# A change to a kernel

A Trainium2 kernel in raw Bass for eight cores. Each change is traced through the code before it is run; then its result is given, and at the end why.

## The inputs

From the reference program:

~~~python
D_MODEL = 1024
BATCH = 4
SEQ = 4096
DEPTH = 1
PLE_DIM = 256
HEAD_DIM = 64
DILATED_CFG = ((128, 1), (512, 4), (2048, 16))
N_GROUPS = 3
HEADS_PER_GROUP = 8
ATT_HEADS = N_GROUPS * HEADS_PER_GROUP
ATT_QKV = ATT_HEADS * HEAD_DIM
ATT_OUT = HEADS_PER_GROUP * HEAD_DIM
ROT_DIM = HEAD_DIM // 4
ROPE_THETA = 500000.0
GLA_HEADS = 4
GLA_DK = 128
GLA_DV = 256
GLA_KEY = GLA_HEADS * GLA_DK
GLA_VAL = GLA_HEADS * GLA_DV
GLA_GATE_RANK = 16
GLA_TAU = 16.0
GLA_CHUNK = 64
EPS = 1e-6
IN_SPLITS = (ATT_QKV, ATT_QKV, ATT_QKV, ATT_OUT,
             GLA_KEY, GLA_KEY, GLA_VAL, GLA_GATE_RANK, GLA_VAL,
             D_MODEL, D_MODEL)
IN_COLS = sum(IN_SPLITS)
def setup_inputs(seed: int = 0) -> dict:
    key = jax.random.key(seed)
    ks = jax.random.split(key, 18)
    f32 = jnp.float32
    def nrm(k, shape, fan_in):
        return jax.random.normal(k, shape, f32) * (fan_in ** -0.5)
    def gain(k, shape):
        return 1.0 + 0.1 * jax.random.normal(k, shape, f32)
    return {
        "x": jax.random.normal(ks[0], (BATCH, SEQ, D_MODEL), f32),
        "p": jax.random.normal(ks[1], (DEPTH, BATCH, SEQ, PLE_DIM), f32),
        "positions": jnp.broadcast_to(jnp.arange(SEQ, dtype=jnp.int32), (BATCH, SEQ)),
        "norm_g": gain(ks[2], (DEPTH, D_MODEL)),
        "w_in": nrm(ks[3], (DEPTH, D_MODEL, IN_COLS), D_MODEL),
        "qk_norm_q": gain(ks[4], (DEPTH, HEAD_DIM)),
        "qk_norm_k": gain(ks[5], (DEPTH, HEAD_DIM)),
        "gla_gate_w2": nrm(ks[6], (DEPTH, GLA_GATE_RANK, GLA_KEY), GLA_GATE_RANK),
        "gla_gate_b": 0.1 * jax.random.normal(ks[7], (DEPTH, GLA_KEY), f32),
        "gla_norm_g": gain(ks[8], (DEPTH, GLA_DV)),
        "w_att_proj": nrm(ks[9], (DEPTH, ATT_OUT, D_MODEL), ATT_OUT),
        "w_gla_proj": nrm(ks[10], (DEPTH, GLA_VAL, D_MODEL), GLA_VAL),
        "w_out": nrm(ks[11], (DEPTH, D_MODEL, D_MODEL), D_MODEL),
        "ple_norm_g": gain(ks[12], (DEPTH, D_MODEL)),
        "w_ple_gate": nrm(ks[13], (DEPTH, D_MODEL, D_MODEL), D_MODEL),
        "w_ple": nrm(ks[14], (DEPTH, PLE_DIM, D_MODEL), PLE_DIM),
    }
~~~

## The kernel

This version passes the check below. Parts that the changes do not touch are left out, as marked.

~~~python
import numpy as np
import ml_dtypes
import concourse.bass as bass
import concourse.mybir as mybir
from concourse.bass_utils import run_bass_kernel_spmd
F32 = mybir.dt.float32
BF16 = mybir.dt.bfloat16
I32 = mybir.dt.int32
AF = mybir.ActivationFunctionType
ALU = mybir.AluOpType
AX = mybir.AxisListType
NPBF = ml_dtypes.bfloat16
D = 1024
T = 2048
NT = T // 128
EPS = 1e-6
# ... lines 17 to 37 left out
        self.d, self.gidx, self.r, self.B, self.halo = d, gidx, r, B, halo
# ... lines 39 to 41 left out
        self.J = B - 16 // d
        self.kt, self.vt, self.qt = tile, tile + 1, tile + 2
        self.prev_halo = False
def _schedule():
    blocks, NB = _blocks()
# ... lines 47 to 49 left out
        for (r, B, halo, bid) in blocks[d]:
# ... lines 51 to 58 left out
    return groups, NB
GRP, NB = _schedule()
# ... lines 61 to 85 stand in the diff
        cols = ((0, C_QA + gi * 512, 512), (512, C_KA + gi * 512, 512), (1024, C_VA + gi * 512, 512))
# ... lines 87 to 91 left out
class Memory:
    def __init__(self, nc):
        self.nc = nc
        self.count = 0
        self.dram(nc)
        self.sbuf()
        self.banks = [nc.alloc_psum_tensor("bank%d" % i, [128, 512], F32).ap() for i in range(8)]
        self.bankb = [b.bitcast(BF16) for b in self.banks]
    def dram(self, nc):
        def din(name, shape, dt):
            return nc.dram_tensor(name, list(shape), dt, kind="ExternalInput").ap()
        self.xs = din("xs", [4096, D], F32)
# ... lines 104 to 107 left out
        self.trif_d = din("trif", [128, 128], F32)
        self.ng_d = din("ng", [128, 8], F32)
# ... lines 110 to 115 stand in the diff
        self.w_pa = din("w_pa", [512, D], F32)
        self.w_pb = din("w_pb", [D, D], F32)
# ... lines 118 to 121 left out
        self.scr = {4: nc.dram_tensor("scr4", [T, 520], BF16, kind="Internal").ap(),
                    16: nc.dram_tensor("scr16", [T, 520], BF16, kind="Internal").ap()}
    def alloc(self, name, shape, dt):
        nbytes = int(np.prod(shape[1:])) * (4 if dt in (F32, I32) else 2)
        off = (self.top + 63) // 64 * 64
        self.top = off + nbytes
        assert self.top <= 229344, ("SBUF overflow", self.top)
        self.count += 1
        return self.nc.alloc_sbuf_tensor_at("%s_%d" % (name, self.count), list(shape), dt, offset=off).ap()
    def ring(self, name, n, shape, dt):
        return [self.alloc(name, shape, dt) for _ in range(n)]
    def sbuf(self):
        self.top = 16512
        self.cbf = self.alloc("cbf", [128, 13 * 128], BF16)
        self.ident = self.cbf[:, 0:128]
# ... lines 137 to 141 left out
        self.pngT = self.alloc("pngT", [128, 8], F32)
        self.gqb = self.alloc("gqb", [128, 64], F32)
# ... lines 144 to 159 stand in the diff
        self.sbuf_final(XBASE, X3)
# ... lines 161 to 167 stand in the diff
        self.posi = self.alloc("posi", [128, NB], I32)
        self.posf = self.alloc("posf", [128, NB], F32)
        self.ang = self.alloc("ang", [128, NB, 8], F32)
# ... lines 171 to 196 stand in the diff
        X3 = self.top
        self.stg3 = self.ring("stg", 2, [128, 1024], F32)
        gb, vb = self.wbuf[1], self.wbuf[0]
# ... lines 200 to 222 left out
        self.top = base
# ... lines 224 to 229 left out
        self.top = base
# ... lines 231 to 235 left out
        self.top = X3
# ... lines 237 to 239 left out
    def sbuf_final(self, base, limit):
        self.top = base
# ... lines 242 to 251 left out
        assert self.top <= limit
    def hsrc(self, L0, n, step, c):
# ... lines 254 to 265 stand in the diff
    "z_in0", "z_in1", "z_in2", "z_cast", "z_ps", "sz", "z_out",
# ... lines 267 to 269 left out
)
# ... lines 271 to 277 stand in the diff
    sp_norm(nc, m, s)
    sp_attention(nc, m, s)
    for c in range(8):
        if c >= 2:
            sp.wait_ge(s["wv_cast"], c - 1)
        elif c == 0:
            sp.wait_ge(s["ua"], 16)
        sp.dma_start(out=m.stg3[c % 2], in_=m.w_in[c * 128:(c + 1) * 128, C_VG:C_VG + 1024]).then_inc(
            s["wv_in%d" % (c % 2)], 16)
    sp_z(nc, m, s)
    sp_merge(nc, m, s)
    sp_final(nc, m, s)
# ... lines 290 to 298 stand in the diff
        if j + 2 < 32:
# ... lines 300 to 306 left out
def sp_attention(nc, m, s):
    sp = nc.sync
    sp.wait_ge(s["xn"], 32)
# ... lines 310 to 326 stand in the diff
            row0 = (512 * c.J + c.r) if c.d == 4 else c.r
            sp.dma_start(out=m.scr[c.d][row0:row0 + 127 * c.d + 1:c.d, :],
                         in_=m.ost[c.m % 3].rearrange("p b e -> p (b e)")).then_inc(s["st_out%d" % (c.m % 3)], 16)
# ... lines 330 to 338 left out
    sp = nc.sync
    for k, (which, c) in enumerate(Z_STEPS):
# ... lines 341 to 348 left out
        sp.dma_start(out=m.stgz[k % 3][:, 0:w], in_=m.w_in[c * 128:(c + 1) * 128, c0:c0 + w]).then_inc(
            s["z_in%d" % (k % 3)], 16)
# ... lines 351 to 370 left out
def sp_merge(nc, m, s):
    sp = nc.sync
    srcs = ((m.w_pa, 4), (m.w_in[:, C_GA:C_GA + 1024], 8), (m.w_pb, 8), (m.w_in[:, C_GB:C_GB + 1024], 8))
    for k, step in enumerate(MERGE_STEPS):
# ... lines 375 to 382 left out
        st = m.stg4[k % 4]
# ... lines 384 to 389 left out
        else:
            src = {"Wo": m.w_out, "Wpg": m.w_pg, "Wpl": m.w_ple}[step[1]]
# ... lines 392 to 395 left out
def sp_final(nc, m, s):
    sp = nc.sync
# ... lines 398 to 401 left out
        sp.dma_start(out=m.stg5[k % 3], in_=m.pT_d[c * 128:(c + 1) * 128, h * 1024:(h + 1) * 1024]).then_inc(
            s["f_in%d" % (k % 3)], 16)
    for J in range(NT):
        if J >= 3:
            sp.wait_ge(s["x1"], 2 * (J - 2))
# ... lines 407 to 413 stand in the diff
    pe_z(nc, m, s)
# ... lines 415 to 420 left out
def pe_norm(nc, m, s):
    pe = nc.tensor
    for j in range(32):
# ... lines 424 to 426 left out
        pv = m.bankb[j % 4][:, 0:1024].rearrange("p (c t) -> p c t", t=128)
# ... lines 428 to 430 left out
def pe_attention(nc, m, s):
# ... lines 432 to 444 stand in the diff
            pe.wait_ge(s["kT"], b.n)
        if b.m >= 1:
# ... lines 447 to 462 stand in the diff
        kT, pkT, qT = m.kT[b.n % 5], m.kT[(b.n - 1) % 5], m.qT[b.m % 4]
        xb, yb = m.banks[4], m.banks[5]
        if st == 0:
            pe.wait_ge(s["kT"], b.n + 1)
            pe.wait_ge(s["qT"], b.m + 1)
# ... lines 468 to 471 left out
        for pi in range(2):
            hp = 2 * st + pi
            for kk, kt in ((0, pkT), (1, kT)):
                reg = slice((2 * pi + kk) * 128, (2 * pi + kk + 1) * 128)
                end = pi == 1 and kk == 1
                pe.matmul(xb[:, reg], lhsT=kt[0:64, hp, :], rhs=qT[0:64, hp, :], start=False, stop=end,
                          skip_group_check=True)
# ... lines 479 to 539 stand in the diff
    pe.wait_ge(s["wv_cast"], 8)
    pe.wait_ge(s["s_zero"], 5)
    pe.wait_ge(s["ua"], 16)
    pe.wait_ge(s["ex"], 192)
    pe.wait_ge(s["qT"], 48)
    def gate_a(j):
# ... lines 546 to 549 left out
        for c in range(8):
            mm = pe.matmul(m.banks[3][0:16, 0:128], lhsT=m.Wgl[:, c, :], rhs=m.hsrc(j * 128, 128, 1, c),
# ... lines 552 to 559 left out
        pe.matmul(m.banks[5], lhsT=m.glr[j % 3], rhs=m.w2aug, start=True, stop=True).then_inc(s["lgt_ps"], 1)
# ... lines 561 to 593 left out
        for half in range(2):
# ... lines 595 to 667 left out
    for k, (tg, which, fc) in enumerate(Z_TILES):
# ... lines 669 to 675 left out
def pe_merge(nc, m, s):
    pe = nc.tensor
    pe.wait_ge(s["z_out"], 48)
    for it in range(32):
# ... lines 680 to 685 left out
        B = [m.banks[(4 * it + k) % 8] for k in range(4)]
        for p, (poff, src, nk, goff) in enumerate(((0, m.uaT, 4, 4), (12, m.ubT, 8, 20))):
# ... lines 688 to 700 left out
def pe_final(nc, m, s):
# ... lines 702 to 706 left out
        for half in range(2):
# ... lines 708 to 713 left out
    def transposes(J):
        pe.wait_ge(s["xm"], J + 1)
        if J >= 1:
            pe.wait_ge(s["xnT"], J)
        tv = m.bankb[2].rearrange("p (c t) -> p c t", t=128)
        for c in range(8):
            t = pe.transpose(out=tv[:, c, :], in_=m.xn5[J % 3][:, c * 128:(c + 1) * 128], identity=m.ident)
        t.then_inc(s["f_tr"], 1)
    def gate(J):
        for half in range(2):
# ... lines 724 to 730 left out
        for half in range(2):
            if J >= 1:
                pe.wait_ge(s["sg5"], 2 * (J - 1) + half + 1)
            for c in range(8):
                mm = pe.matmul(m.banks[5 + half], lhsT=m.xnT[J % 2][:, c, :],
                               rhs=m.Wpg[:, c, half * 512:(half + 1) * 512], start=(c == 0), stop=(c == 7))
            mm.then_inc(s["pg_mm"], 1)
    out_proj(0)
    for J in range(NT):
        if J + 1 < NT:
            out_proj(J + 1)
        transposes(J)
# ... lines 743 to 749 stand in the diff
    act_norm(nc, m, s)
# ... lines 751 to 755 left out
def act_norm(nc, m, s):
# ... lines 757 to 766 stand in the diff
    stats(1)
    for j in range(32):
        if j + 2 < 32:
            stats(j + 2)
        if j % 2 == 0:
            act.wait_ge(s["x_tr"], j + 1)
            dst = (m.hTh if j < 16 else m.hTo)[:, :, (j % 16) * 128:(j % 16 + 1) * 128]
            pv = m.bankb[j % 4][:, 0:1024].rearrange("p (c t) -> p c t", t=128)
            act.activation(out=dst, in_=pv, func=AF.Copy).then_inc(s["hT_act"], 1)
def act_attention(nc, m, s):
    act = nc.scalar
    act.wait_ge(s["xn"], 32)
    act.wait_ge(s["x_tr"], 32)
    act.wait_ge(s["w1_cast"], 24)
# ... lines 781 to 836 stand in the diff
                continue
            buf, o, c0, w, cc = steps[k]
# ... lines 839 to 849 stand in the diff
    act.wait_ge(s["ua"], 16)
    act.wait_ge(s["ua_tr"], 16)
# ... lines 852 to 859 stand in the diff
            act.wait_ge(s["lgt_ps"], j - 2)
        act.activation(out=m.glr[j % 3][0:16, :], in_=m.banks[3][0:16, 0:128], func=AF.Copy).then_inc(s["glr"], 1)
# ... lines 862 to 883 left out
        for half in range(2):
# ... lines 885 to 894 left out
        J = j - 16
# ... lines 896 to 982 left out
        col = m.ss5[:, J:J + 1]
# ... lines 984 to 990 left out
    for J in range(NT):
# ... lines 992 to 998 left out
        for half in range(2):
# ... lines 1000 to 1004 left out
def dve_program(nc, m, s):
# ... lines 1006 to 1029 left out
    dve_gla(nc, m, s)
# ... lines 1031 to 1039 stand in the diff
        v.reciprocal(out=col, in_=col).then_inc(s["x_rec"], 1)
# ... lines 1041 to 1047 stand in the diff
        v.tensor_scalar(out=m.wbuf[0][:, c, o:o + w], in0=m.stg1[k % 3][:, 0:w], scalar1=m.ngT[:, c:c + 1], scalar2=None,
                        op0=ALU.mult).then_inc(s["w1_cast"], 1)
# ... lines 1050 to 1055 stand in the diff
            v.wait_ge(s["x_tr"], j + 1)
            dst = (m.hTh if j < 16 else m.hTo)[:, :, (j % 16) * 128:(j % 16 + 1) * 128]
            pv = m.bankb[j % 4][:, 0:1024].rearrange("p (c t) -> p c t", t=128)
            v.tensor_copy(out=dst, in_=pv).then_inc(s["hT_dve"], 1)
        if 1 <= j <= 24:
# ... lines 1061 to 1160 stand in the diff
                        op0=ALU.mult).then_inc(s["wv_cast"], 1)
# ... lines 1162 to 1203 left out
        J = j - 16
# ... lines 1205 to 1244 left out
    for k, (which, c) in enumerate(Z_STEPS):
# ... lines 1246 to 1249 left out
    for k, (tg, which, fc) in enumerate(Z_TILES):
# ... lines 1251 to 1286 left out
def dve_final(nc, m, s):
# ... lines 1288 to 1296 left out
        for half in range(2):
# ... lines 1298 to 1306 left out
    def normalise(J):
        col = m.ss5[:, J:J + 1]
        v.wait_ge(s["f_root"], J + 1)
        v.reciprocal(out=col, in_=col).then_inc(s["f_rec"], 1)
        v.wait_ge(s["f_rec"], J + 1)
        if J >= 3:
            v.wait_ge(s["f_tr"], J - 2)
        v.tensor_scalar(out=m.xn5[J % 3], in0=m.x1[J % 3], scalar1=col, scalar2=None, op0=ALU.mult).then_inc(s["xm"], 1)
    residual(0)
    normalise(0)
    for J in range(NT):
# ... lines 1318 to 1320 left out
        for half in range(2):
# ... lines 1322 to 1329 left out
            v.tensor_tensor(out=m.o5[J % 2][:, hc], in0=sg, in1=m.x1[J % 3][:, hc], op=ALU.add).then_inc(s["of"], 1)
def pool_program(nc, m, s):
    pool = nc.gpsimd
    pool.wait_ge(s["xn"], 32)
# ... lines 1334 to 1352 stand in the diff
    pool.wait_ge(s["out_st0"], 128)
# ... lines 1354 to 1364 left out
def _host_consts(hf):
    p = np.arange(128)
    kp, qp = p[:, None], p[None, :]
    ident = np.eye(128, dtype=np.float32)
    m_prev = np.where(kp >= qp, 0.0, NEG).astype(np.float32)
    m_cur = np.where(kp <= qp, 0.0, NEG).astype(np.float32)
    m_halo = m_prev if hf == 1 else np.full((128, 128), NEG, np.float32)
    tri = (kp <= qp).astype(np.float32)
# ... lines 1373 to 1378 stand in the diff
    blocks, NB = _blocks()
    half = 8
    inv = np.power(np.float32(500000.0), -np.arange(half, dtype=np.float32) * np.float32(2.0) / np.float32(16)).astype(np.float32)
    invf = np.ascontiguousarray(np.broadcast_to(inv[None, :], (128, 8))).astype(np.float32)
    w2aug = np.zeros((32, 512), np.float32)
    w2aug[0:16] = gla_gate_w2[0]
    w2aug[16] = gla_gate_b[0]
    shared = {
        "invf": invf,
        "ng": np.ascontiguousarray(norm_g[0].reshape(8, 128).T),
# ... lines 1389 to 1394 stand in the diff
        "w_pb": np.ascontiguousarray(w_gla_proj[0]), "w_out": np.ascontiguousarray(w_out[0]),
        "w_pg": np.ascontiguousarray(w_ple_gate[0]), "w_ple": np.ascontiguousarray(w_ple[0]),
    }
    in_maps = []
    for core in range(8):
        b, hf = core // 2, core % 2
        cbf, tri = _host_consts(hf)
        xs = np.zeros((4096, D), np.float32)
# ... lines 1403 to 1430 left out
~~~

## The check

Each version is built for the chip and then run in the instruction-level simulator with its race detector on. The run must end, and the outputs must be finite and agree with the reference within bounds. A version can fail by a data race, a semaphore race, a deadlock, NaN or inf, wrong values, a read of memory that it has not written, or a refusal by the build. The simulator fills memory that was never written with NaN and refuses most reads of bytes that still belong to an earlier tile.

## Change 1, to the kernel above

~~~diff
--- before.py
+++ after.py
@@ -61,25 +61,24 @@
 ALLB = [b for g in GRP for b in g]
 NTILE = ALLB[-1].qt + 1
 OWN_THROUGH = [sum(1 for b in ALLB[:i + 1] if not b.halo) for i in range(NB)]
-TILE_SEQ = []
+FREED_BY = {}
 for _b in ALLB:
-    TILE_SEQ.append((_b.n, "k"))
+    FREED_BY[_b.kt] = ("k_free", _b.n + 1)
+    FREED_BY[_b.vt] = ("v_free", _b.n + 1)
     if not _b.halo:
-        TILE_SEQ.append((_b.n, "q"))
-NORM_K = {}
-NORM_Q = {}
-for _w, (_n, _what) in enumerate(TILE_SEQ):
-    (NORM_K if _what == "k" else NORM_Q)[_n] = _w
+        FREED_BY[_b.qt] = ("q_free", _b.m + 1)
+TILE_DONE = [FREED_BY[_t] for _b in ALLB for _t in ([_b.kt] if _b.halo else [_b.kt, _b.qt])]
 def n_iter(g):
     return len(GRP[g]) + 3
 def iterations():
     for g in range(3):
         L = GRP[g]
-        for i in range(n_iter(g)):
+        for i in range(n_iter(g) + (1 if g == 2 else 0)):
             a = L[i] if i < len(L) else None
             b = L[i - 2] if 0 <= i - 2 < len(L) else None
             c = L[i - 3] if 0 <= i - 3 < len(L) and not L[i - 3].halo else None
-            yield g, i, a, b, c
+            e = L[i - 4] if 0 <= i - 4 < len(L) and g == 2 and not L[i - 4].halo else None
+            yield g, i, a, b, c, e
 def group_steps(g):
     if g < 2:
         gi = GROUPS[g + 1][1]
@@ -110,6 +109,7 @@
         self.png_d = din("png", [128, 8], F32)
         self.gq_d = din("gqb", [128, 64], F32)
         self.gk_d = din("gkb", [128, 64], F32)
+        self.gqk_d = din("gqk", [128, 2], F32)
         self.gn_d = din("gnb", [128, 256], F32)
         self.w2_d = din("w2aug", [32, 512], F32)
         self.w_in = din("w_in", [D, 10256], F32)
@@ -144,16 +144,19 @@
         self.gkb = self.alloc("gkb", [128, 64], F32)
         self.gnb = self.alloc("gnb", [128, 256], F32)
         self.w2aug = self.alloc("w2aug", [32, 512], F32)
-        self.cosT = self.alloc("cosT", [128, NB, 8], F32)
-        self.sinT = self.alloc("sinT", [128, NB, 8], F32)
+        self.gqk = self.alloc("gqk", [128, 2], F32)
+        self.gprod = self.alloc("gprod", [128, 1], F32)
         self.hTo = self.alloc("hTo", [128, 8, T], BF16)
         self.hTh = self.alloc("hTh", [128, 8, T], BF16)
         self.uaT = self.alloc("uaT", [128, 4, T], BF16)
         XBASE = self.top
         self.wbuf = self.ring("wbuf", 2, [128, 8, 1536], BF16)
         XW = self.top
-        self.sbuf_norm(XW)
-        self.sbuf_attention(XW)
+        self.cosg = self.alloc("cosg", [128, NB, 2, 16], F32)
+        self.sing = self.alloc("sing", [128, NB, 2, 16], F32)
+        XA = self.top
+        self.sbuf_norm(XA)
+        self.sbuf_attention(XA)
         X3 = self.sbuf_gla(XW)
         self.sbuf_z(XBASE)
         self.sbuf_merge(XBASE, XW, X3)
@@ -161,7 +164,7 @@
     def sbuf_norm(self, base):
         self.top = base
         self.stg1 = self.ring("stg", 3, [128, 512], F32)
-        self.xt = self.ring("xt", 8, [128, D], F32)
+        self.xt = self.ring("xt", 6, [128, D], F32)
         self.xn = self.ring("xn", 4, [128, D], BF16)
         self.junk = self.alloc("junk", [128, D], BF16)
         self.ss1 = self.alloc("ss", [128, 32], F32)
@@ -171,26 +174,27 @@
         self.angr = self.ring("angr", 2, [128, NB, 8], F32)
         self.invt = self.alloc("invt", [128, 8], F32)
         self.kf = self.alloc("kf", [128, NB, 8], F32)
+        self.sinT = self.alloc("sinT", [128, NB, 8], F32)
+        self.cosT = self.alloc("cosT", [128, NB, 8], F32)
     def sbuf_attention(self, base):
         self.top = base
         self.stg2 = self.ring("stg", 4, [128, 512], F32)
         self.ost = self.ring("ost", 3, [128, 2, 260], BF16)
-        self.nat4 = self.ring("nat", 5, [128, 2, 260], BF16)
-        self.nat16 = self.ring("nat", 5, [128, 2, 260], BF16)
+        self.nat4 = self.ring("nat", 3, [128, 2, 260], BF16)
+        self.nat16 = self.ring("nat", 3, [128, 2, 260], BF16)
         self.sqs = self.ring("sqs", 2, [128, 512], F32)
-        self.ssq = self.ring("ssq", 4, [128, 8], F32)
-        self.raw = self.ring("raw", 4, [128, 8, 64], F32)
-        self.t16 = self.ring("tr", 2, [128, 8, 16], F32)
-        self.rtmp = self.ring("rtmp", 2, [128, 4, 8, 8], F32)
-        self.qn = self.ring("qn", 3, [128, 8, 64], BF16)
-        self.kn = self.ring("kn", 3, [128, 8, 64], BF16)
+        self.ssq = self.ring("ssq", 2, [128, 8], F32)
+        self.rs = self.ring("rs", 2, [128, 8], F32)
+        self.t16 = self.ring("tr", 2, [128, 2, 8, 16], F32)
+        self.rt1 = self.alloc("rt1", [128, 2, 8, 16], F32)
+        self.rt2 = self.alloc("rt2", [128, 2, 8, 16], F32)
+        self.kqn = self.ring("kqn", 3, [128, 2, 8, 64], BF16)
         self.qT = self.ring("qT", 4, [128, 4, 128], BF16)
         self.kT = self.ring("kT", 5, [128, 4, 128], BF16)
         self.V = self.ring("V", 7, [128, 8, 65], BF16)
         self.PT = self.ring("PT", 4, [128, 512], BF16)
-        self.pmA = self.alloc("pmA", [128, 2, 260], F32)
-        self.rl = self.alloc("rl", [128, 8], F32)
-        self.uab = self.alloc("uab", [128, 8, 64], BF16)
+        self.rl = self.ring("rl", 2, [128, 4], F32)
+        self.uab = self.ring("uab", 2, [128, 8, 64], BF16)
     def sbuf_gla(self, base):
         self.top = base
         self.ubT = self.alloc("ubT", [128, 8, T], BF16)
@@ -254,12 +258,12 @@
         src, s = (self.hTh, L0) if L0 < T else (self.hTo, L0 - T)
         return src[:, c, s:s + (n - 1) * step + 1:step]
 SIGNALS = (
-    "const_in", "pos_in", "x_in0", "x_in1", "x_in2", "x_in3", "x_in4", "x_in5", "x_in6", "x_in7",
+    "const_in", "pos_in", "x_in0", "x_in1", "x_in2", "x_in3", "x_in4", "x_in5",
     "w1_in0", "w1_in1", "w1_in2", "w2_in0", "w2_in1", "w2_in2", "w2_in3",
     "posf", "ang", "angstep", "angle", "table", "x_sq", "x_root", "x_rec", "xn", "x_tr", "hT_act", "hT_dve", "w1_cast",
-    "v_one", "proj", "proj_out", "sq", "ssq", "ln", "rs", "nrm", "g16", "gain", "rot4", "on", "tr", "kT", "qT",
-    "scores", "ex", "pv", "pvA_out", "pvB_out", "pvB1_out", "pm", "rl", "uab", "ua_tr", "ua", "w2_cast",
-    "st_out0", "st_out1", "st_out2", "nat_in0", "nat_in1", "nat_in2", "nat_in3", "nat_in4",
+    "v_one", "k_mm", "v_mm", "q_mm", "k_free", "v_free", "q_free", "sqk", "sqq", "ssq", "rs", "kn", "qn", "rt1", "rt2",
+    "gtab", "rot", "tr", "kT", "qT", "scores", "ex", "pv", "pvA_out", "pvB_out", "rl", "uab", "ua_tr", "ua", "w2_cast", "gprod",
+    "st_out0", "st_out1", "st_out2", "nat_in0", "nat_in1", "nat_in2",
     "wv_in0", "wv_in1", "wv_cast", "s_zero", "glr_ps", "glr", "lgt_ps", "ef", "sp", "lgh", "lgl", "k_ps", "q_ps",
     "cum_ps", "ek", "eq", "v_ps", "vg", "ktT", "qtT", "kt_ps", "ktk", "att_ps", "am", "o_ps", "kv_ps", "stmp", "Sb", "Sf",
     "osq", "oln", "ors", "ubb", "ub_ps", "ubT",
@@ -271,7 +275,7 @@
 def sp_program(nc, m, s):
     sp = nc.sync
     for dst, src in ((m.cbf, m.cbf_d), (m.trif, m.trif_d), (m.ngT, m.ng_d), (m.pngT, m.png_d), (m.gqb, m.gq_d),
-                     (m.gkb, m.gk_d), (m.gnb, m.gn_d), (m.w2aug, m.w2_d)):
+                     (m.gkb, m.gk_d), (m.gqk, m.gqk_d), (m.gnb, m.gn_d), (m.w2aug, m.w2_d)):
         sp.dma_start(out=dst, in_=src).then_inc(s["const_in"], 16)
     sp.dma_start(out=m.posi, in_=m.posb).then_inc(s["pos_in"], 16)
     sp.dma_start(out=m.invt, in_=m.invf).then_inc(s["pos_in"], 16)
@@ -290,9 +294,9 @@
 def sp_norm(nc, m, s):
     sp = nc.sync
     def x_load(j):
-        if j >= 8:
-            sp.wait_ge(s["xn"], j - 7)
-        sp.dma_start(out=m.xt[j % 8], in_=m.xs[j * 128:(j + 1) * 128, :]).then_inc(s["x_in%d" % (j % 8)], 16)
+        if j >= 6:
+            sp.wait_ge(s["xn"], j - 5)
+        sp.dma_start(out=m.xt[j % 6], in_=m.xs[j * 128:(j + 1) * 128, :]).then_inc(s["x_in%d" % (j % 6)], 16)
     x_load(0)
     x_load(1)
     for j in range(32):
@@ -310,17 +314,17 @@
     sp.wait_ge(s["w1_cast"], 24)
     sp.wait_ge(s["x_tr"], 32)
     step = 0
-    for g, i, a, b, c in iterations():
+    for g, i, a, b, c, e in iterations():
         steps = group_steps(g)
-        if a is not None and a.d == 1 and not a.halo:
-            if a.J == 0:
+        if b is not None and b.d == 1 and not b.halo:
+            if b.J == 0:
                 for k in range(3):
                     sp.wait_ge(s["st_out%d" % k], 16 * len(range(k, 32, 3)))
-            if a.J >= 5:
-                sp.wait_ge(s["pm"], a.J - 4)
+            if b.J >= 3:
+                sp.wait_ge(s["pv"], 4 * (32 + b.J - 3) + 4)
             for nat, dd in ((m.nat4, 4), (m.nat16, 16)):
-                sp.dma_start(out=nat[a.J % 5].rearrange("p b e -> p (b e)"),
-                             in_=m.scr[dd][a.J * 128:(a.J + 1) * 128, :]).then_inc(s["nat_in%d" % (a.J % 5)], 16)
+                sp.dma_start(out=nat[b.J % 3].rearrange("p b e -> p (b e)"),
+                             in_=m.scr[dd][b.J * 128:(b.J + 1) * 128, :]).then_inc(s["nat_in%d" % (b.J % 3)], 16)
         if c is not None and c.d != 1:
             sp.wait_ge(s["pvA_out"], c.m + 1)
             sp.wait_ge(s["pvB_out"], c.m + 1)
@@ -407,7 +411,7 @@
         sp.dma_start(out=m.xt5[J % 3], in_=m.xs[T + J * 128:T + (J + 1) * 128, :]).then_inc(s["xr_in%d" % (J % 3)], 16)
 def pe_program(nc, m, s):
     pe = nc.tensor
-    pe.wait_ge(s["const_in"], 128)
+    pe.wait_ge(s["const_in"], 144)
     pe_norm(nc, m, s)
     pe_attention(nc, m, s)
     pe_gla(nc, m, s)
@@ -432,13 +436,14 @@
     pe = nc.tensor
     hT_wait(pe, s, 31)
     pe.wait_ge(s["w1_cast"], 24)
-    def project(b, tile, col):
+    def project(b, tile, col, done):
         W = m.wbuf[b.gidx % 2][:, :, col:col + 512]
         if tile >= 3:
-            pe.wait_ge(s["proj_out"], tile - 2)
+            who, count = FREED_BY[tile - 3]
+            pe.wait_ge(s[who], count)
         for c in range(8):
             mm = pe.matmul(m.banks[tile % 3], lhsT=m.hsrc(b.L0, 128, b.d, c), rhs=W[:, c, :], start=(c == 0), stop=(c == 7))
-        mm.then_inc(s["proj"], 1)
+        mm.then_inc(s[done], 1)
     def transposes(b):
         pvw = m.bankb[3].rearrange("p (w c t) -> p w c t", w=2, t=128)
         if b.n >= 1:
@@ -447,16 +452,24 @@
             pe.wait_ge(s["qT"], b.m)
         if b.d == 1 and b.J >= 2:
             pe.wait_ge(s["ua"], b.J - 1)
-        items = [(0, m.kn[b.n % 3], NORM_K[b.n])]
-        if not b.halo:
-            items.append((1, m.qn[b.m % 3], NORM_Q[b.n]))
-        for w, src, wi in items:
-            flat = src.rearrange("p h e -> p (h e)")
-            pe.wait_ge(s["on"], wi + 1)
-            pe.wait_ge(s["gain"], wi + 1)
+        pe.wait_ge(s["rot"], b.n + 1)
+        for w in range(1 if b.halo else 2):
+            flat = m.kqn[b.n % 3][:, w].rearrange("p h e -> p (h e)")
             for c in range(4):
                 t = pe.transpose(out=pvw[:, w, c, :], in_=flat[:, c * 128:(c + 1) * 128], identity=m.ident)
         t.then_inc(s["tr"], 1)
+    def out_transposes(e):
+        pvt = m.bankb[3][:, 0:512].rearrange("p (c t) -> p c t", t=128)
+        flat = m.uab[e.J % 2].rearrange("p h e -> p (h e)")
+        pe.wait_ge(s["uab"], 2 * e.J + 2)
+        last = GRP[2][min(e.J + 2, 16)]
+        pe.wait_ge(s["kT"], last.n + 1)
+        pe.wait_ge(s["qT"], last.m + 1)
+        if e.J >= 1:
+            pe.wait_ge(s["ua"], e.J)
+        for k in range(4):
+            t = pe.transpose(out=pvt[:, k, :], in_=flat[:, k * 128:(k + 1) * 128], identity=m.ident)
+        t.then_inc(s["ua_tr"], 1)
     def scores(b, st):
         call = 2 * b.m + st
         msk = m.mask4h if b.prev_halo else m.mask4
@@ -479,61 +492,62 @@
                 mm = pe.matmul(yb[:, reg], lhsT=kt[64:128, hp, :], rhs=qT[64:128, hp, :], start=False, stop=end,
                                skip_group_check=True)
         mm.then_inc(s["scores"], 1)
+    def others(b, st):
+        J = b.J
+        pe.wait_ge(s["nat_in%d" % (J % 3)], 32 * (J // 3 + 1))
+        if J >= 1:
+            pe.wait_ge(s["uab"], 2 * (J - 1) + st + 1)
+        else:
+            pe.wait_ge(s["pvA_out" if st == 0 else "pvB_out"], b.m)
+        out = m.banks[6 + st][:, 0:260]
+        pe.matmul(out, lhsT=m.ident, rhs=m.nat4[J % 3][:, st, :], start=True, stop=False, skip_group_check=True)
+        pe.matmul(out, lhsT=m.ident, rhs=m.nat16[J % 3][:, st, :], start=False, stop=False, skip_group_check=True)
     def pv(b, st, which):
         e = 4 * b.m + 2 * st + which
         V, pV, PT = m.V[b.n % 7], m.V[(b.n - 1) % 7], m.PT[e % 4]
         bank = m.banks[6 + st]
-        if which == 0 and b.m >= 1:
-            if st == 0:
-                pe.wait_ge(s["pvA_out"], b.m)
-            else:
-                if b.m <= 32:
-                    pe.wait_ge(s["pvB_out"], b.m)
-                else:
-                    pe.wait_ge(s["pvB1_out"], b.m - 32)
+        if which == 0 and b.m >= 1 and b.d != 1:
+            pe.wait_ge(s["pvA_out" if st == 0 else "pvB_out"], b.m)
         if which == 0 and st == 0:
-            pe.wait_ge(s["proj_out"], b.vt + 1)
+            pe.wait_ge(s["v_free"], b.n + 1)
         pe.wait_ge(s["ex"], e + 1)
         for pi in range(2):
             h = 2 * (2 * st + pi) + which
             reg = bank[:, (h % 4) * 65:(h % 4) * 65 + 65]
-            pe.matmul(reg, lhsT=PT[:, (2 * pi) * 128:(2 * pi + 1) * 128], rhs=pV[:, h, :], start=True, stop=False)
-            mm = pe.matmul(reg, lhsT=PT[:, (2 * pi + 1) * 128:(2 * pi + 2) * 128], rhs=V[:, h, :], start=False, stop=True)
+            pe.matmul(reg, lhsT=PT[:, (2 * pi) * 128:(2 * pi + 1) * 128], rhs=pV[:, h, :], start=(b.d != 1), stop=False,
+                      skip_group_check=True)
+            mm = pe.matmul(reg, lhsT=PT[:, (2 * pi + 1) * 128:(2 * pi + 2) * 128], rhs=V[:, h, :], start=False, stop=True,
+                           skip_group_check=True)
         mm.then_inc(s["pv"], 1)
     pe.wait_ge(s["v_one"], 7)
     steps_done = 0
-    for g, i, a, b, c in iterations():
+    for g, i, a, b, c, e in iterations():
         if i == 0 and g > 0:
             steps_done += len(group_steps(g - 1))
             pe.wait_ge(s["w2_cast"], steps_done)
-        if a is not None:
-            project(a, a.kt, 512)
-            project(a, a.vt, 1024)
-            if not a.halo:
-                project(a, a.qt, 0)
         if c is not None:
             scores(c, 0)
-            if b is not None:
-                transposes(b)
+        if a is not None:
+            project(a, a.kt, 512, "k_mm")
+        if c is not None:
+            if c.d == 1:
+                others(c, 0)
             pv(c, 0, 0)
+            pv(c, 0, 1)
             scores(c, 1)
-            pv(c, 0, 1)
+        if a is not None:
+            project(a, a.vt, 1024, "v_mm")
+        if e is not None:
+            out_transposes(e)
+        if c is not None:
+            if c.d == 1:
+                others(c, 1)
             pv(c, 1, 0)
             pv(c, 1, 1)
-            if c.d == 1:
-                pvt = m.bankb[3][:, 0:512].rearrange("p (c t) -> p c t", t=128)
-                flat = m.uab.rearrange("p h e -> p (h e)")
-                pe.wait_ge(s["uab"], c.J + 1)
-                if b is not None:
-                    pe.wait_ge(s["kT"], b.n + 1)
-                    pe.wait_ge(s["qT"], b.m + 1)
-                if c.J >= 1:
-                    pe.wait_ge(s["ua"], c.J)
-                for k in range(4):
-                    t = pe.transpose(out=pvt[:, k, :], in_=flat[:, k * 128:(k + 1) * 128], identity=m.ident)
-                t.then_inc(s["ua_tr"], 1)
-        elif b is not None:
+        if b is not None:
             transposes(b)
+        if a is not None and not a.halo:
+            project(a, a.qt, 0, "q_mm")
 def pe_gla(nc, m, s):
     pe = nc.tensor
     pe.wait_ge(s["w2_cast"], 72)
@@ -743,7 +757,7 @@
         gate(J)
 def act_program(nc, m, s):
     act = nc.scalar
-    act.wait_ge(s["const_in"], 128)
+    act.wait_ge(s["const_in"], 144)
     for k, dst in enumerate((m.sinT, m.cosT)):
         act.wait_ge(s["angle"], k + 1)
         act.activation(out=dst, in_=m.angr[k], func=AF.Sin).then_inc(s["table"], 1)
@@ -757,10 +771,10 @@
     act = nc.scalar
     def stats(j):
         col = m.ss1[:, j:j + 1]
-        act.wait_ge(s["x_in%d" % (j % 8)], 16 * (j // 8 + 1))
+        act.wait_ge(s["x_in%d" % (j % 6)], 16 * (j // 6 + 1))
         if j >= 1:
             act.wait_ge(s["x_sq"], j)
-        act.activation(out=m.junk, in_=m.xt[j % 8], func=AF.Square, accum_out=col).then_inc(s["x_sq"], 1)
+        act.activation(out=m.junk, in_=m.xt[j % 6], func=AF.Square, accum_out=col).then_inc(s["x_sq"], 1)
         act.wait_ge(s["x_sq"], j + 1)
         act.activation(out=col, in_=col, func=AF.Sqrt, scale=1.0 / D, bias=EPS).then_inc(s["x_root"], 1)
     stats(0)
@@ -781,56 +795,37 @@
     act.wait_ge(s["x_sq"], 32)
     act.wait_ge(s["x_root"], 32)
     act.wait_ge(s["v_one"], 7)
-    pending = []
+    act.wait_ge(s["gprod"], 1)
     cast = 0
-    def early(wi, tile):
-        bank = m.banks[tile % 3]
-        act.wait_ge(s["proj"], tile + 1)
-        if wi >= 2:
-            act.wait_ge(s["ssq"], wi - 1)
-        act.activation(out=m.sqs[wi % 2], in_=bank, func=AF.Square).then_inc(s["sq"], 1)
-        if wi >= 4:
-            act.wait_ge(s["g16"], wi - 3)
-            act.wait_ge(s["gain"], wi - 3)
-        act.activation(out=m.raw[wi % 4].rearrange("p h e -> p (h e)"), in_=bank, func=AF.Copy).then_inc(s["proj_out"], 1)
-    for g, i, a, b, c in iterations():
+    for g, i, a, b, c, e in iterations():
+        if c is not None:
+            act_exp(nc, m, s, c, 0)
         if a is not None:
-            early(NORM_K[a.n], a.kt)
-            act.wait_ge(s["proj"], a.vt + 1)
+            act.wait_ge(s["k_mm"], a.n + 1)
+            if a.n + a.m >= 2:
+                act.wait_ge(s["ssq"], a.n + a.m - 1)
+            act.activation(out=m.sqs[(a.n + a.m) % 2], in_=m.banks[a.kt % 3], func=AF.Square, scale=0.125).then_inc(
+                s["sqk"], 1)
+        if c is not None:
+            act_exp(nc, m, s, c, 1)
+        if a is not None:
+            act.wait_ge(s["v_mm"], a.n + 1)
             if a.n >= 7 and OWN_THROUGH[a.n - 6]:
                 act.wait_ge(s["pv"], 4 * OWN_THROUGH[a.n - 6])
             act.activation(out=m.V[a.n % 7][:, :, 0:64], in_=m.banks[a.vt % 3].rearrange("p (h e) -> p h e", e=64),
-                           func=AF.Copy).then_inc(s["proj_out"], 1)
-            if not a.halo:
-                early(NORM_Q[a.n], a.qt)
-        if c is not None:
-            for st in range(2):
-                act.wait_ge(s["scores"], 2 * c.m + st + 1)
-                for which in range(2):
-                    e = 4 * c.m + 2 * st + which
-                    if e >= 4:
-                        act.wait_ge(s["pv"], e - 3)
-                    act.activation(out=m.PT[e % 4], in_=m.banks[4 + which], func=AF.Exp, scale=0.125).then_inc(s["ex"], 1)
+                           func=AF.Copy).then_inc(s["v_free"], 1)
+        if c is not None and c.d != 1:
+            act.wait_ge(s["pv"], 4 * c.m + 4)
+            if c.m >= 3:
+                act.wait_ge(s["st_out%d" % (c.m % 3)], 16 * (c.m // 3))
+            act.activation(out=m.ost[c.m % 3][:, 1, :], in_=m.banks[7][:, 0:260], func=AF.Copy).then_inc(s["pvB_out"], 1)
         if b is not None and not b.halo:
             pvw = m.bankb[3].rearrange("p (w c t) -> p w c t", w=2, t=128)
             act.wait_ge(s["tr"], b.n + 1)
             act.wait_ge(s["kT"], b.n + 1)
             if b.m >= 4:
                 act.wait_ge(s["scores"], 2 * (b.m - 3))
-            act.activation(out=m.qT[b.m % 4], in_=pvw[:, 1], func=AF.Copy).then_inc(s["qT"], 1)
-        if c is not None and c.d != 1:
-            act.wait_ge(s["pv"], 4 * c.m + 4)
-            if c.m >= 3:
-                act.wait_ge(s["st_out%d" % (c.m % 3)], 16 * (c.m // 3))
-            act.activation(out=m.ost[c.m % 3][:, 1, :], in_=m.banks[7][:, 0:260], func=AF.Copy).then_inc(s["pvB_out"], 1)
-        if a is not None:
-            ws = [NORM_K[a.n]] + ([] if a.halo else [NORM_Q[a.n]])
-            for wi in ws:
-                act.wait_ge(s["ssq"], wi + 1)
-                act.activation(out=m.ssq[wi % 4], in_=m.ssq[wi % 4], func=AF.Ln, scale=1.0 / 64, bias=EPS).then_inc(s["ln"], 1)
-            for wi in ws:
-                act.wait_ge(s["ln"], wi + 1)
-                act.activation(out=m.ssq[wi % 4], in_=m.ssq[wi % 4], func=AF.Exp, scale=-0.5).then_inc(s["rs"], 1)
+            act.activation(out=m.qT[b.m % 4], in_=pvw[:, 1], func=AF.Copy, scale=m.gprod).then_inc(s["qT"], 1)
         steps = group_steps(g)
         for k in range(2 * i - 2, min(2 * i, len(steps))):
             if k < 0:
@@ -839,11 +834,26 @@
             act.wait_ge(s["w2_in%d" % (cast % 4)], 16 * (cast // 4 + 1))
             if k == 0:
                 first = GRP[g][0]
-                if first.kt >= 1:
-                    act.wait_ge(s["proj"], first.kt)
+                if first.n >= 1:
+                    act.wait_ge(s["k_mm"], first.n)
+                    act.wait_ge(s["v_mm"], first.n)
+                    act.wait_ge(s["q_mm"], first.m)
             act.activation(out=m.wbuf[buf][:, cc, o:o + w], in_=m.stg2[cast % 4][:, 0:w], func=AF.Copy,
                            scale=m.ngT[:, cc:cc + 1]).then_inc(s["w2_cast"], 1)
             cast += 1
+        if a is not None and not a.halo:
+            act.wait_ge(s["q_mm"], a.m + 1)
+            act.wait_ge(s["ssq"], a.n + a.m)
+            act.activation(out=m.sqs[(a.n + a.m + 1) % 2], in_=m.banks[a.qt % 3], func=AF.Square, scale=0.125).then_inc(
+                s["sqq"], 1)
+def act_exp(nc, m, s, c, st):
+    act = nc.scalar
+    act.wait_ge(s["scores"], 2 * c.m + st + 1)
+    for which in range(2):
+        e = 4 * c.m + 2 * st + which
+        if e >= 4:
+            act.wait_ge(s["pv"], e - 3)
+        act.activation(out=m.PT[e % 4], in_=m.banks[4 + which], func=AF.Exp, scale=0.125).then_inc(s["ex"], 1)
 def act_gla(nc, m, s):
     act = nc.scalar
     act.wait_ge(s["s_zero"], 5)
@@ -852,8 +862,8 @@
     act.wait_ge(s["w2_cast"], 72)
     act.wait_ge(s["ex"], 192)
     act.wait_ge(s["qT"], 48)
-    act.wait_ge(s["rs"], len(TILE_SEQ))
-    act.wait_ge(s["proj_out"], NTILE)
+    act.wait_ge(s["rot"], NB)
+    act.wait_ge(s["qn"], 48)
     def gate_a(j):
         act.wait_ge(s["glr_ps"], j + 1)
         if j >= 3:
@@ -1031,9 +1041,22 @@
     dve_z(nc, m, s)
     dve_merge(nc, m, s)
     dve_final(nc, m, s)
+def dve_tables(nc, m, s):
+    v = nc.vector
+    v.tensor_tensor(out=m.gprod, in0=m.gqk[:, 0:1], in1=m.gqk[:, 1:2], op=ALU.mult).then_inc(s["gprod"], 1)
+    v.wait_ge(s["table"], 2)
+    for w, gain in enumerate((m.gkb, m.gqb)):
+        for half in range(2):
+            here = slice(8 * half, 8 * half + 8)
+            there = slice(8 - 8 * half, 16 - 8 * half)
+            v.tensor_tensor(out=m.cosg[:, :, w, here], in0=m.cosT, in1=gain[:, here].unsqueeze(1).to_broadcast([128, NB, 8]),
+                            op=ALU.mult)
+            x = v.scalar_tensor_tensor(out=m.sing[:, :, w, here], in0=m.sinT, scalar=-1.0 if half == 0 else 1.0,
+                                       in1=gain[:, there].unsqueeze(1).to_broadcast([128, NB, 8]), op0=ALU.mult, op1=ALU.mult)
+    x.then_inc(s["gtab"], 1)
 def dve_norm(nc, m, s):
     v = nc.vector
-    v.wait_ge(s["const_in"], 128)
+    v.wait_ge(s["const_in"], 144)
     def normalise(j):
         col = m.ss1[:, j:j + 1]
         v.wait_ge(s["x_root"], j + 1)
@@ -1041,7 +1064,7 @@
         v.wait_ge(s["x_rec"], j + 1)
         if j >= 4:
             v.wait_ge(s["x_tr"], j - 3)
-        v.tensor_scalar(out=m.xn[j % 4], in0=m.xt[j % 8], scalar1=col, scalar2=None, op0=ALU.mult).then_inc(s["xn"], 1)
+        v.tensor_scalar(out=m.xn[j % 4], in0=m.xt[j % 6], scalar1=col, scalar2=None, op0=ALU.mult).then_inc(s["xn"], 1)
     def cast(k):
         _, o, c0, w, c = FIRST_STEPS[k]
         v.wait_ge(s["w1_in%d" % (k % 3)], 16 * (k // 3 + 1))
@@ -1050,6 +1073,8 @@
     normalise(0)
     normalise(1)
     for j in range(32):
+        if j == 2:
+            dve_tables(nc, m, s)
         if j + 2 < 32:
             normalise(j + 2)
         if j % 2 == 1:
@@ -1061,100 +1086,96 @@
             cast(j - 1)
 def dve_attention(nc, m, s):
     v = nc.vector
-    v.wait_ge(s["table"], 2)
+    v.wait_ge(s["gtab"], 1)
     v.wait_ge(s["x_sq"], 32)
     v.wait_ge(s["x_tr"], 32)
     v.wait_ge(s["xn"], 32)
     v.wait_ge(s["w1_cast"], 24)
-    def normalise(a):
-        items = [(NORM_K[a.n], m.gkb, m.kn[a.n % 3])]
+    def norm_tile(n_tile, sq_sem, sq_count, tile, n, w, done):
+        bank = m.banks[tile % 3].rearrange("p (h e) -> p h e", e=64)
+        x = n_tile % 2
+        v.wait_ge(s[sq_sem], sq_count)
+        if n_tile >= 2:
+            v.wait_ge(s["rs"], n_tile - 1)
+        v.tensor_reduce(out=m.ssq[x], in_=m.sqs[x].rearrange("p (h e) -> p h e", e=64), axis=AX.X, op=ALU.add).then_inc(
+            s["ssq"], 1)
+        v.wait_ge(s["rs"], n_tile + 1)
+        if n >= 2:
+            v.wait_ge(s["rt1"], n - 1)
+            v.wait_ge(s["rt2"], n - 1)
+        if n >= 3:
+            v.wait_ge(s["tr"], n - 2)
+        v.tensor_tensor(out=m.t16[n % 2][:, w], in0=bank[:, :, 0:16], in1=m.rs[x].to_broadcast([128, 8, 16]), op=ALU.mult)
+        v.tensor_tensor(out=m.kqn[n % 3][:, w, :, 16:64], in0=bank[:, :, 16:64], in1=m.rs[x].to_broadcast([128, 8, 48]),
+                        op=ALU.mult).then_inc(s[done], 1)
+    def rotary(a):
+        nw = 1 if a.halo else 2
+        t = m.t16[a.n % 2][:, 0:nw]
+        swapped = t.rearrange("p w h (a b) -> p w h a b", a=2)[:, :, :, 1::-1, :]
+        cb = m.cosg[:, a.n, 0:nw].unsqueeze(2).to_broadcast([128, nw, 8, 16])
+        v.wait_ge(s["k_free"], a.n + 1)
         if not a.halo:
-            items.append((NORM_Q[a.n], m.gqb, m.qn[a.m % 3]))
-        cb = m.cosT[:, a.n, :].unsqueeze(1).to_broadcast([128, 8, 8])
-        sb = m.sinT[:, a.n, :].unsqueeze(1).to_broadcast([128, 8, 8])
-        for wi, gb, on in items:
-            v.wait_ge(s["sq"], wi + 1)
-            if wi >= 4:
-                v.wait_ge(s["nrm"], wi - 3)
-            v.tensor_reduce(out=m.ssq[wi % 4], in_=m.sqs[wi % 2].rearrange("p (h e) -> p h e", e=64), axis=AX.X,
-                            op=ALU.add).then_inc(s["ssq"], 1)
-        for wi, gb, on in items:
-            v.wait_ge(s["rs"], wi + 1)
-            raw = m.raw[wi % 4]
-            v.wait_ge(s["proj_out"], a.kt + 1 if wi == NORM_K[a.n] else a.qt + 1)
-            v.tensor_tensor(out=raw, in0=raw, in1=m.ssq[wi % 4].to_broadcast([128, 8, 64]), op=ALU.mult).then_inc(
-                s["nrm"], 1)
-        for wi, gb, on in items:
-            v.wait_ge(s["nrm"], wi + 1)
-            if wi >= 2:
-                v.wait_ge(s["rot4"], wi - 1)
-            v.tensor_tensor(out=m.t16[wi % 2], in0=m.raw[wi % 4][:, :, 0:16],
-                            in1=gb[:, 0:16].unsqueeze(1).to_broadcast([128, 8, 16]), op=ALU.mult).then_inc(s["g16"], 1)
-        for k, (half, tab) in enumerate(((0, cb), (1, sb), (1, cb), (0, sb))):
-            for wi, gb, on in items:
-                if k == 0:
-                    v.wait_ge(s["g16"], wi + 1)
-                    if wi >= 2:
-                        v.wait_ge(s["on"], wi - 1)
-                t = m.t16[wi % 2][:, :, 8 * half:8 * half + 8]
-                x = v.tensor_tensor(out=m.rtmp[wi % 2][:, k], in0=t, in1=tab, op=ALU.mult)
-                if k == 3:
-                    x.then_inc(s["rot4"], 1)
-        for wi, gb, on in items:
-            rt = m.rtmp[wi % 2]
-            v.wait_ge(s["rot4"], wi + 1)
-            if a.n >= 3:
-                v.wait_ge(s["tr"], a.n - 2)
-            v.tensor_tensor(out=on[:, :, 0:8], in0=rt[:, 0], in1=rt[:, 1], op=ALU.subtract)
-        for wi, gb, on in items:
-            rt = m.rtmp[wi % 2]
-            v.tensor_tensor(out=on[:, :, 8:16], in0=rt[:, 2], in1=rt[:, 3], op=ALU.add).then_inc(s["on"], 1)
-    for g, i, a, b, c in iterations():
+            v.wait_ge(s["q_free"], a.m + 1)
+        if a.n >= 1:
+            v.wait_ge(s["rot"], a.n)
+        v.tensor_tensor(out=m.rt1[:, 0:nw], in0=t, in1=cb, op=ALU.mult).then_inc(s["rt1"], 1)
+        sb = m.sing[:, a.n, 0:nw].unsqueeze(2).to_broadcast([128, nw, 8, 16])
+        v.tensor_tensor(out=m.rt2[:, 0:nw].rearrange("p w h (a b) -> p w h a b", a=2), in0=swapped,
+                        in1=sb.rearrange("p w h (a b) -> p w h a b", a=2), op=ALU.mult).then_inc(s["rt2"], 1)
+        v.wait_ge(s["rt1"], a.n + 1)
+        v.wait_ge(s["rt2"], a.n + 1)
+        v.tensor_tensor(out=m.kqn[a.n % 3][:, 0:nw, :, 0:16], in0=m.rt1[:, 0:nw], in1=m.rt2[:, 0:nw], op=ALU.add).then_inc(
+            s["rot"], 1)
+    def merged(c, st):
+        J = c.J
+        b4 = m.banks[6 + st][:, 0:260].rearrange("p (h e) -> p h e", e=65)
+        v.wait_ge(s["pv"], 4 * c.m + 2 * st + 2)
+        if J >= 1:
+            v.wait_ge(s["uab"], 2 * J + st - 1)
+        v.reciprocal(out=m.rl[st], in_=b4[:, :, 64]).then_inc(s["rl"], 1)
+        v.wait_ge(s["rl"], 2 * J + st + 1)
+        if J >= 2:
+            v.wait_ge(s["ua_tr"], J - 1)
+        v.tensor_tensor(out=m.uab[J % 2][:, 4 * st:4 * st + 4, :], in0=b4[:, :, 0:64],
+                        in1=m.rl[st].to_broadcast([128, 4, 64]), op=ALU.mult).then_inc(s["uab"], 1)
+    own_before = None
+    for g, i, a, b, c, e in iterations():
+        if own_before is not None:
+            p = own_before
+            norm_tile(p.n + p.m + 1, "sqq", p.m + 1, p.qt, p.n, 1, "q_free")
+            rotary(p)
+        own_before = a if a is not None and not a.halo else None
+        if c is not None:
+            if c.d != 1:
+                v.wait_ge(s["pv"], 4 * c.m + 2)
+                if c.m >= 3:
+                    v.wait_ge(s["st_out%d" % (c.m % 3)], 16 * (c.m // 3))
+                v.tensor_copy(out=m.ost[c.m % 3][:, 0, :], in_=m.banks[6][:, 0:260]).then_inc(s["pvA_out"], 1)
+            else:
+                merged(c, 0)
+        if a is not None:
+            norm_tile(a.n + a.m, "sqk", a.n + 1, a.kt, a.n, 0, "k_free")
+            if a.halo:
+                rotary(a)
+        if e is not None:
+            v.wait_ge(s["ua_tr"], e.J + 1)
+            pvt = m.bankb[3][:, 0:512].rearrange("p (c t) -> p c t", t=128)
+            v.tensor_copy(out=m.uaT[:, :, e.J * 128:(e.J + 1) * 128], in_=pvt).then_inc(s["ua"], 1)
+        if c is not None and c.d == 1:
+            merged(c, 1)
         if b is not None:
             pvw = m.bankb[3].rearrange("p (w c t) -> p w c t", w=2, t=128)
             v.wait_ge(s["tr"], b.n + 1)
             if b.n >= 5 and OWN_THROUGH[b.n - 4]:
                 v.wait_ge(s["scores"], 2 * OWN_THROUGH[b.n - 4])
             v.tensor_copy(out=m.kT[b.n % 5], in_=pvw[:, 0]).then_inc(s["kT"], 1)
-        if c is not None and c.d != 1:
-            v.wait_ge(s["pv"], 4 * c.m + 2)
-            if c.m >= 3:
-                v.wait_ge(s["st_out%d" % (c.m % 3)], 16 * (c.m // 3))
-            v.tensor_copy(out=m.ost[c.m % 3][:, 0, :], in_=m.banks[6][:, 0:260]).then_inc(s["pvA_out"], 1)
-        elif c is not None:
-            J = c.J
-            v.wait_ge(s["nat_in%d" % (J % 5)], 32 * (J // 5 + 1))
-            for hb in range(2):
-                v.wait_ge(s["pv"], 4 * c.m + 2 * hb + 2)
-                if J >= 1:
-                    v.wait_ge(s["uab"], J)
-                v.tensor_tensor(out=m.pmA[:, hb, :], in0=m.banks[6 + hb][:, 0:260], in1=m.nat4[J % 5][:, hb, :],
-                                op=ALU.add).then_inc(s["pvA_out" if hb == 0 else "pvB1_out"], 1)
-                v.wait_ge(s["pvA_out" if hb == 0 else "pvB1_out"], c.m + 1 if hb == 0 else J + 1)
-                x = v.tensor_tensor(out=m.pmA[:, hb, :], in0=m.pmA[:, hb, :], in1=m.nat16[J % 5][:, hb, :], op=ALU.add)
-                if hb == 1:
-                    x.then_inc(s["pm"], 1)
-            pm4 = m.pmA.rearrange("p b (h e) -> p (b h) e", e=65)
-            v.wait_ge(s["pm"], J + 1)
-            v.reciprocal(out=m.rl, in_=pm4[:, :, 64]).then_inc(s["rl"], 1)
-            v.wait_ge(s["rl"], J + 1)
-            if J >= 1:
-                v.wait_ge(s["ua_tr"], J)
-            v.tensor_tensor(out=m.uab, in0=pm4[:, :, 0:64], in1=m.rl.to_broadcast([128, 8, 64]), op=ALU.mult).then_inc(
-                s["uab"], 1)
-            v.wait_ge(s["ua_tr"], J + 1)
-            pvt = m.bankb[3][:, 0:512].rearrange("p (c t) -> p c t", t=128)
-            v.tensor_copy(out=m.uaT[:, :, J * 128:(J + 1) * 128], in_=pvt).then_inc(s["ua"], 1)
-        if a is not None:
-            normalise(a)
 def dve_gla(nc, m, s):
     v = nc.vector
     v.wait_ge(s["w2_cast"], 72)
-    v.wait_ge(s["proj"], NTILE)
+    v.wait_ge(s["v_mm"], NB)
     v.wait_ge(s["pv"], 192)
     v.wait_ge(s["ua"], 16)
-    v.wait_ge(s["gain"], len(TILE_SEQ))
-    v.wait_ge(s["rs"], len(TILE_SEQ))
+    v.wait_ge(s["rot"], NB)
     for c in range(8):
         v.wait_ge(s["wv_in%d" % (c % 2)], 16 * (c // 2 + 1))
         v.tensor_scalar(out=m.Wvg[:, c, :], in0=m.stg3[c % 2], scalar1=m.ngT[:, c:c + 1], scalar2=None,
@@ -1334,19 +1355,15 @@
     pool.wait_ge(s["x_sq"], 32)
     pool.wait_ge(s["x_tr"], 32)
     pool.wait_ge(s["table"], 2)
-    pool.wait_ge(s["const_in"], 128)
+    pool.wait_ge(s["const_in"], 144)
     for V in m.V:
         pool.memset(V[:, :, 64:65], 1.0).then_inc(s["v_one"], 1)
-    for b in ALLB:
-        items = [(NORM_K[b.n], m.gkb, m.kn[b.n % 3])]
-        if not b.halo:
-            items.append((NORM_Q[b.n], m.gqb, m.qn[b.m % 3]))
-        for wi, gb, on in items:
-            pool.wait_ge(s["nrm"], wi + 1)
-            if b.n >= 3:
-                pool.wait_ge(s["tr"], b.n - 2)
-            pool.tensor_tensor(out=on[:, :, 16:64], in0=m.raw[wi % 4][:, :, 16:64],
-                               in1=gb[:, 16:64].unsqueeze(1).to_broadcast([128, 8, 48]), op=ALU.mult).then_inc(s["gain"], 1)
+    for k in range(NB + 48):
+        pool.wait_ge(s["ssq"], k + 1)
+        if k >= 2:
+            pool.wait_ge(s[TILE_DONE[k - 2][0]], TILE_DONE[k - 2][1])
+        pool.tensor_scalar(out=m.rs[k % 2], in0=m.ssq[k % 2], scalar1=EPS, scalar2=-0.5, op0=ALU.add,
+                           op1=ALU.pow).then_inc(s["rs"], 1)
     for J in range(NT):
         pool.wait_ge(s["of"], 2 * J + 2)
         pool.dma_start(out=m.out_d[J * 128:(J + 1) * 128, :], in_=m.o5[J % 2]).then_inc(s["out_st%d" % (J % 2)], 16)
@@ -1373,6 +1390,8 @@
     cbf = np.concatenate([ident, m_prev, m_cur, m_halo, tri, m_prev, m_cur, m_prev, m_cur,
                           m_halo, m_cur, m_halo, m_cur], axis=1).astype(NPBF)
     return cbf, tri
+def _other_gain(g):
+    return np.tile(np.concatenate([np.ones(16, np.float32), g[16:]]), 2).astype(np.float32)
 _CACHE = {}
 def _prep_inputs(x, p, positions, norm_g, w_in, qk_norm_q, qk_norm_k, gla_gate_w2, gla_gate_b,
                  gla_norm_g, w_att_proj, w_gla_proj, w_out, ple_norm_g, w_ple_gate, w_ple):
@@ -1389,6 +1408,7 @@
         "png": np.ascontiguousarray(ple_norm_g[0].reshape(8, 128).T),
         "gqb": np.ascontiguousarray(np.broadcast_to(qk_norm_q[0][None, :], (128, 64))),
         "gkb": np.ascontiguousarray(np.broadcast_to(qk_norm_k[0][None, :], (128, 64))),
+        "gqk": np.ascontiguousarray(np.stack([_other_gain(qk_norm_q[0]), _other_gain(qk_norm_k[0])], axis=1)),
         "gnb": np.ascontiguousarray(np.broadcast_to(gla_norm_g[0][None, :], (128, 256))),
         "w2aug": w2aug,
         "w_in": np.ascontiguousarray(w_in[0]), "w_pa": np.ascontiguousarray(w_att_proj[0]),
~~~

### Trace

1. Hunks in order.
 - FREED_BY and TILE_DONE replace TILE_SEQ and NORM_K/NORM_Q; `iterations()` also yields e = L[i-4] in group 2, with one more trip.
 - New input `gqk`.
 - SBUF: cosT/sinT move to the norm area; cosg/sing sit after wbuf; xt 8→6, nat 5→3; rs, rt1, rt2 and kqn are new; rl and uab become rings.
 - SIGNALS: adds k_mm, v_mm, q_mm, k_free, v_free, q_free, sqk, sqq, kn, qn, rt1, rt2, gtab, rot, gprod; drops proj, proj_out, sq, ln, nrm, g16, gain, rot4, on, pm, pvB1_out.
 - SP: 9 constant loads, x_load modulo 6, nat loads keyed to b.
 - PE: project, transposes, out_transposes, others (nat added by identity matmul in banks 6/7), new order.
 - ACT: Square from PSUM, V copy, exps, qT scaled by gprod, new gla waits.
 - DVE: dve_tables, norm_tile, rotary, merged, new gla waits.
 - Pool: rs by add and pow. Host: gqk.

2. Constants. Nine loads add 16 each, 144, and the printed waits read 144. gprod reads gqk in DVE after `v.wait_ge(s["const_in"], 144)`. cosT/sinT are written by ACT; dve_tables waits `table` 2 first. gtab rides on the last table write. All covered.

3. Space. NB = 32+20+17 = 69. cosg and sing take 8832 bytes each. Base 16512, cbf 3328, small constants about 4350 (some lines left out), three hT/uaT buffers 81920, wbuf 49152: XW is near 155264 and XA near 172928. Norm area: stg 6144, xt 24576, xn 8192, junk 2048, ss 128, posi/posf 640, seven 69×8 tables and invt about 13470: about 55200, top 228128. Attention: stg 8192, ost 3264, nat 6528, sqs 4096, ssq+rs 256, t16 2048, rt1+rt2 2048, kqn 6144, qT 4096, kT 5120, V 7616, PT 4096, rl 128, uab 2048: 55680, top 228608. Both lie below 229344, narrowly; the hidden constant lines leave a small doubt.

4. Overlay. Does an attention write hit live sinT/cosT? The tables are read by DVE at j == 2, before later `xn` increments; SP, ACT and Pool wait for xn 32. ACT waits gprod as well. Ordered.

5. xt ring. x_load(6) waits xn 1, so tile 0 is normalised; x_load(31) waits xn 26, tile 25. x_in counters use j//6+1. Correct.

6. Projection banks. Tile t waits for the reader of t-3. Pattern of d=16: halo k,v = 0,1; own k,v,q = 2,3,4; halo k = 5 waits for tile 2's k_free; own k = 7 waits for tile 4's q_free, which DVE gives at the start of the trip after that own block. k_free follows rs, ssq and sqk, so the ACT read is finished too. No collision.

7. Norm tiles. Index n+m for k, n+m+1 for q. sqs slot reuse: k waits ssq n+m-1, q waits ssq n+m; both free the tile two back. ssq slot waits rs n_tile-1; Pool's rs slot waits TILE_DONE[k-2], the DVE read of that slot. kqn[n%3] waits tr n-2 (block n-3); t16[n%2] waits rt1 and rt2 n-1. The rotary waits k_free and q_free, whose instructions follow the t16 writes. Closed.

8. PSUM sums for d=1. `others` starts with start=True on 260 columns, then nat16 accumulates, and pv uses start=False. The Trainium skill's PSUM page says a first_mm clears the bank's bits and later writes add where the bit is set, so the sum is right. For d≠1 each 65-column group is opened and closed before the next start, so clearing bits loses nothing. others(J) waits uab 2J-1 (st 0) or 2J (st 1), both after the reads of that bank; at J=0 it waits pvA_out or pvB_out 32, all of d≠1.

9. Bank 3. At trip i, e.J = i-5 and `last` is GRP[2][i-3], the block transposed at i-1; kT and qT of it are awaited. Then transposes(b), b.J = i-3, waits ua i-4 = e.J+1. First: i=5, e.J=0, ua 1. Last: i=20, e.J=15, min gives index 16. Ordered, and DVE's ua copy sits before merged(c,1) and kT, so no cycle arises there.

10. nat ring. Load J waits pv 4*(32+J-3)+4, the whole of block J-3, hence its `others`. PE waits 32*(J//3+1): both DMAs of the slot landed. J=0 waits all st_out first.

11. Gain placement. gqk holds 1 on 16 dims and g on the others, for two heads on 128 partitions; qT is scaled by gq·gk. Rotated dims take own gains through cosg and sing: half 0 uses -sin with the other half's gain. Algebra agrees.

12. Handoff to GLA. dve_gla waits v_mm 69, which alone does not cover the last q projection's read of wbuf; `pv` 192 comes later on PE, whose matmuls complete in program order by the skill's tensor-engine page. Covered.

13. act_gla: `act.wait_ge(s["rot"], NB)` and `act.wait_ge(s["qn"], 48)`. Who increments each? rot: the last add of rotary, 69 times. None names qn. Both `"kn"` and `"qn"` are first added to SIGNALS by this diff, so unchanged hidden lines should not increment them. q_free reaches 48; qn stays 0.

14. Consequence: ACT stops at 48 before gate_a, never writes glr, PE's gate matmuls wait for `glr`, and DVE, SP and Pool then wait behind. Every schedule reaches it, since attention drains without it.

15. Weighing: the attention rewrite holds in its counts and orders; the space margin is thin but positive. The certain fault is the ACT wait on a semaphore with no producer. The forecast is a hang at the start of GLA.

Verdict before the run: it deadlocks (chance of passing: 4 in 100).

### Result

The version was refused by the build.

~~~text
AssertionError: tensor_scalar on nc.gpsimd: op0=add and op1=pow must each be one of bypass, add, subtract, mult, max, min, is_equal, is_gt, is_ge, is_le, is_lt, the Pool engine's TENSOR_SCALAR op set (neuron-cc: NCC_IXCG966 "Instruction engine check failed (Pool)"; a bit-vector op pair is a Vector-engine-only form there, NCC_IBIR766). not_equal and the bit-vector ops run on nc.vector.tensor_scalar; divide, pow, mod and abs_max on neither engine's tensor_scalar
  line 1444, in kernel: _CACHE["nc"] = build_program()
  line 1380, in build_program: pool_program(nc, m, s)
  line 1365, in pool_program: pool.tensor_scalar(out=m.rs[k % 2], in0=m.ssq[k % 2], scalar1=EPS, scalar2=-0.5, op0=ALU.add,
~~~

## Why change 1 failed

Another version passed the same check. Against the failing version (the hunks that bear on the fault; 3 others are left out):

~~~diff
--- before.py
+++ after.py
@@ -797,9 +797,20 @@
     act.wait_ge(s["v_one"], 7)
     act.wait_ge(s["gprod"], 1)
     cast = 0
+    own_before = None
+    def inverse_root(k):
+        act.wait_ge(s["ssq"], k + 1)
+        if k >= 2:
+            act.wait_ge(s[TILE_DONE[k - 2][0]], TILE_DONE[k - 2][1])
+        act.activation(out=m.rs[k % 2], in_=m.ssq[k % 2], func=AF.Ln, bias=EPS).then_inc(s["lnv"], 1)
+        act.wait_ge(s["lnv"], k + 1)
+        act.activation(out=m.rs[k % 2], in_=m.rs[k % 2], func=AF.Exp, scale=-0.5).then_inc(s["rs"], 1)
     for g, i, a, b, c, e in iterations():
         if c is not None:
             act_exp(nc, m, s, c, 0)
+        if own_before is not None:
+            inverse_root(own_before.n + own_before.m + 1)
+        own_before = a if a is not None and not a.halo else None
         if a is not None:
             act.wait_ge(s["k_mm"], a.n + 1)
             if a.n + a.m >= 2:
@@ -809,6 +820,7 @@
         if c is not None:
             act_exp(nc, m, s, c, 1)
         if a is not None:
+            inverse_root(a.n + a.m)
             act.wait_ge(s["v_mm"], a.n + 1)
             if a.n >= 7 and OWN_THROUGH[a.n - 6]:
                 act.wait_ge(s["pv"], 4 * OWN_THROUGH[a.n - 6])
@@ -1358,12 +1370,6 @@
     pool.wait_ge(s["const_in"], 144)
     for V in m.V:
         pool.memset(V[:, :, 64:65], 1.0).then_inc(s["v_one"], 1)
-    for k in range(NB + 48):
-        pool.wait_ge(s["ssq"], k + 1)
-        if k >= 2:
-            pool.wait_ge(s[TILE_DONE[k - 2][0]], TILE_DONE[k - 2][1])
-        pool.tensor_scalar(out=m.rs[k % 2], in0=m.ssq[k % 2], scalar1=EPS, scalar2=-0.5, op0=ALU.add,
-                           op1=ALU.pow).then_inc(s["rs"], 1)
     for J in range(NT):
         pool.wait_ge(s["of"], 2 * J + 2)
         pool.dma_start(out=m.out_d[J * 128:(J + 1) * 128, :], in_=m.o5[J % 2]).then_inc(s["out_st%d" % (J % 2)], 16)
~~~

The builder stops while `pool_program` emits its first reciprocal root: `pool.tensor_scalar(out=m.rs[k % 2], in0=m.ssq[k % 2], scalar1=EPS, scalar2=-0.5, op0=ALU.add, op1=ALU.pow)`. The rule comes from the message: on `nc.gpsimd`, both operations of a `tensor_scalar` must be in a short list. `add` is in it; `pow` is not, and the message says that `nc.vector.tensor_scalar` does not take `pow` either. The refusal comes while the instruction is being emitted, before anything runs, so semaphore values play no part in it.

The repair deletes the Pool loop and computes the same quantity on ACT in `inverse_root`: `AF.Ln` with `bias=EPS`, then `AF.Exp` with `scale=-0.5`, which is exp(-0.5·ln(ssq+EPS)) = (ssq+EPS)^-0.5. That removes the illegal operation rather than silencing the check, and it returns to the Ln and Exp pair of the first kernel.

The hunks printed above do not touch `act.wait_ge(s["qn"], 48)`; what the three left-out hunks do to it is not shown. No printed line increments `qn`. That is a second fault: by the code, ACT would likely stay at that wait. Not run, because the build stopped first.

On a chip. The build refuses this version, so no program exists and nothing reaches a chip.

The trace in hindsight. Step 1 named "Pool: rs by add and pow", and step 7 treated the instruction only as a link in the slot order: "Pool's rs slot waits TILE_DONE[k-2]". No step asked whether the Pool engine's `tensor_scalar` accepts `op1=ALU.pow`; its legality was assumed. The printed line was enough to raise that question: it moves a power onto an engine whose Pool block in the first kernel held a multiplying `tensor_tensor`, a memset and DMA starts.

The finding of steps 13 and 14, a wait on `qn` with no producer in the new code, stands as a reading of the code; a version that passes cannot keep that wait without a producer, though the hunk that would settle it is not printed. It would come second, since a refusal by the build precedes any run. Step 15's ranking put a run-time fault first without clearing the build.

Step 3 miscounts the norm tables: posf and posi apart, ang, two angr, kf, sinT and cosT are six tables of 2208 bytes, not "seven". Its sum, "about 13470", is right for six tables and invt, since `alloc` starts each at a multiple of 64 bytes, which gives 13472.

To carry over. When a change moves arithmetic to another engine's `tensor_scalar`, check each of its ops against the set that this engine accepts before tracing semaphores; for Pool the message leaves out `pow`.
